# A change to a kernel

A Trainium2 kernel in Tile. Each change is traced through the code before it is run; then its result is given, and at the end why.

## The inputs

From the reference program:

~~~python
D_MODEL = 1024
BATCH = 1
SEQ = 512
DEPTH = 1
DEC_BATCH = 8
DEC_SEQ = 8
PAST_LEN = 4096
PAGE_SIZE = 128
D_MIX = D_MODEL
LRU_WIDTH = D_MIX // 2
LRU_HEADS = 8
LRU_HEAD_DIM = LRU_WIDTH // LRU_HEADS
LRU_C = 8.0
CONV_W = 4
POOL_WIDTH = D_MIX - LRU_WIDTH
POOL_WINDOWS = (2, 4, 8, 16)
POOL_GROUPS = len(POOL_WINDOWS)
POOL_GROUP_DIM = POOL_WIDTH // POOL_GROUPS
POOL_MAX = max(POOL_WINDOWS)
D_FF = 2816
MEM_LEN = 256
XA_HEADS = 4
XA_HEAD_DIM = D_MODEL // XA_HEADS
EPS = 1e-6
kernel_name = "hymba_rglru_pool_macaron_memxattn_step"
~~~

The reference program's inputs, by name, type and shape:

~~~text
x_prompt: float32 [1, 512, 1024]
x_sample: float32 [8, 8, 1024]
mem_prompt: float32 [1, 256, 1024]
state_conv: float32 [1, 8, 3, 512]
state_lru: float32 [1, 8, 512]
state_pool: float32 [1, 8, 15, 512]
cache_mem_k: float32 [1, 8, 256, 4, 256]
cache_mem_v: float32 [1, 8, 256, 4, 256]
ffn1_norm: float32 [1, 1024]
ffn1_w_gate: float32 [1, 1024, 2816]
ffn1_w_up: float32 [1, 1024, 2816]
ffn1_w_down: float32 [1, 2816, 1024]
mix_norm: float32 [1, 1024]
w_in: float32 [1, 1024, 1536]
conv_w: float32 [1, 4, 512]
conv_b: float32 [1, 512]
lru_wa: float32 [1, 8, 64, 64]
lru_ba: float32 [1, 512]
lru_wx: float32 [1, 8, 64, 64]
lru_bx: float32 [1, 512]
lru_lambda: float32 [1, 512]
pool_w: float32 [1, 4, 128, 128]
pool_scale: float32 [1, 512]
w_out: float32 [1, 1024, 1024]
xattn_norm: float32 [1, 1024]
mem_norm: float32 [1, 1024]
xattn_wq: float32 [1, 1024, 1024]
xattn_wk: float32 [1, 1024, 1024]
xattn_wv: float32 [1, 1024, 1024]
xattn_wo: float32 [1, 1024, 1024]
ffn2_norm: float32 [1, 1024]
ffn2_w_gate: float32 [1, 1024, 2816]
ffn2_w_up: float32 [1, 1024, 2816]
ffn2_w_down: float32 [1, 2816, 1024]
final_norm: float32 [1024]
~~~

## The kernel

This version passes the check below. Parts that the changes do not touch are left out, as marked.

~~~python
from collections import deque
from contextlib import ExitStack
import concourse.bass as bass
import concourse.tile as tile
from concourse import mybir
from concourse.masks import make_identity
from concourse._compat import with_exitstack
F32 = mybir.dt.float32
F32R = mybir.dt.float32r
AF = mybir.ActivationFunctionType
ALU = mybir.AluOpType
AX = mybir.AxisListType
PSUM = bass.MemoryType.PSUM
P = 128
DC = 8
TP, TS = 512, 64
T = TP + TS
HT = T // 2
# ... lines 19 to 21 left out
PLAIN = (16, 2), (18, 4)
NQ = DC // 2
TAIL = ((0, 320), (320, T))
WARM = 6
WRB, WSB = 6, 4
KP = DC // 2
N11, N12, N21, N22, T1, T2, T3 = range(7)
T4 = N12
LC = 4
NB, ST = 8, 8
CW = 4
CS = TP + CW - 1
CE = CS + NB * (ST + CW - 1)
CN = CE - (CW - 1)
LB, PB = 12, 4
PW = 15
PS = TP + PW
PE_ = PS + NB * (ST + PW)
WINS = (2, 4, 8, 16)
# ... lines 41 to 46 stand in the diff
    ("g1", 8), ("gm", 8), ("gx", 8), ("g2", 8), ("gf", 8), ("gk", 8),
    ("cw", 16), ("cb", 4), ("ba", 4), ("bx", 4), ("lam", 4), ("ps", 4), ("ic", 15),
):
    _C[_name] = _n
    _n += _w
NCONST = _n
NSTATE = LC * NB * 3 + LC * NB + LC * NB * PW
O_PC, O_SC = 0, 12
O_PL, O_SL = 108, 112
O_PP, O_SP = 144, 204
NSMALL = 684
@with_exitstack
def hybrid_step(ctx, tc, a):
    nc = tc.nc
    v, s, te = nc.vector, nc.scalar, nc.tensor
    const = ctx.enter_context(tc.tile_pool(name="const", bufs=1))
    wp = ctx.enter_context(tc.tile_pool(name="wp", bufs=WSB))
    rows = ctx.enter_context(tc.tile_pool(name="rows", bufs=2))
    now, ends = {}, {}
    def begin(name, **kw):
        cm = tc.tile_pool(name=name, reuse_waits="tile", **{"bufs": 1, **kw})
        now[name] = cm.__enter__()
        ends[name] = cm
        return now[name]
    def end(*names):
        for name in names:
            ends.pop(name).__exit__(None, None, None)
            now.pop(name)
    def f(ap):
        return ap.bitcast(F32)
    def halves(ap):
        return ap.rearrange("p (h n) -> p h n", h=2)
    def bank(name):
        return now["ps"].tile([P, 2, 512], F32, tag="ps", bufs=4, name=name)
    cst = const.tile([P, NCONST], F32, name="cst")
    nc.scalar.dma_start(cst, a["consts"])
    def col(name, i=0):
        c = _C[name] + i
        return cst[:, c:c + 1]
    x = const.tile([P, DC, T], F32, name="x")
    pair_ = const.tile([P, 2], F32, name="ones")
    ones, eps = pair_[:, 0:1], pair_[:, 1:2]
    v.memset(ones, 1.0 / (DC * P))
    v.memset(eps, EPS)
    ident = const.tile([P, P], F32, name="ident")
    make_identity(nc, ident)
# ... lines 93 to 102 stand in the diff
    def after_(i, j):
        tc.add_manual_dep(i.ins, j.ins.name, mybir.DependencyInfo(
            mybir.DependencyClass.NoSync, mybir.DependencyReason.DATA), reason="order")
    def mm(*args, **kw):
        i = te.matmul(*args, **kw)
        latest[0] = i.ins
        if "ff" in now:
            if chain[0] is not None:
                tc.add_manual_dep(i.ins, chain[0].name, mybir.DependencyInfo(
                    mybir.DependencyClass.NoSync, mybir.DependencyReason.DATA), reason="order")
            chain[0] = i.ins
        return i
    warm = now["ff"].tile([P, 512], F32, tag="u", bufs=2, name="warm")
    for _ in range(WARM):
# ... lines 117 to 124 left out
    def background(n=1):
        for _ in range(min(n, len(jobs) + len(added))):
# ... lines 127 to 138 left out
    def split(hi, lo, src, scale=None):
        if scale is None:
            i = cast[0] = s.copy(hi, src)
            if first[0] is not None:
                after_(i, first[0])
            return v.tensor_tensor(out=lo, in0=src, in1=f(hi), op=ALU.subtract)
        s.activation(hi, src, AF.Copy, scale=scale)
        return v.scalar_tensor_tensor(out=lo, in0=src, scalar=scale, in1=f(hi), op0=ALU.mult, op1=ALU.subtract)
    def panel(dram, n, m, name, behind=None, load_behind=None):
        raw = wp.tile([P, n, m], F32, tag="wr", bufs=WRB, name=f"wr_{name}")
        i = nc.sync.dma_start(raw, dram)
        if load_behind is not None:
            after_(i, load_behind)
        hi = wp.tile([P, n, m], F32R, tag="wh", name=f"wh_{name}")
        lo = wp.tile([P, n, m], F32R, tag="wl", name=f"wl_{name}")
        i = split(hi, lo, raw)
        if behind is not None:
            after_(i, behind)
        return hi, lo
    def mm3(out, w, xx, first, last):
        (wh, wl), (xh, xl) = w, xx
        steps = ((wh, xh), (wh, xl), (wl, xh))
        for i, (lhs, rhs) in enumerate(steps):
            for o, r in zip(out, rhs):
                mm(o, lhsT=lhs, rhs=r, start=first and i == 0, stop=last and i == 2)
    def outs(ps, n=HT):
        return [ps[:, h, :n] for h in range(2)]
    def project(ps, w, xx, order=range(DC), hs=(0, 1), first=True, last=True):
        order = list(order)
        for i, k in enumerate(order):
            mm3([ps[:, h, :HT] for h in hs], (w[0][:, k, :], w[1][:, k, :]),
                [[t[:, k, h * HT:(h + 1) * HT] for h in hs] for t in xx],
                first and i == 0, last and i == len(order) - 1)
    def operand(name, pool):
        return [pool.tile([P, DC, T], F32R, tag="A", bufs=2, name=f"{name}{i}") for i in "hl"]
    class Norm:
        def __init__(self, gain, name, pool):
            self.gain, self.name = gain, name
            self.xx = operand(name, pool)
            self.acc = rows.tile([P, T], F32, tag="acc", bufs=1, name=f"acc_{name}")
        def split(self, j):
            split(self.xx[0][:, j, :], self.xx[1][:, j, :], x[:, j, :], col(self.gain, j))
        def add(self, j):
            self.split(j)
            square_sum(self.acc, j)
        def start(self, ps):
            self.q = row_factor([self.acc], self.name, ps[:, 1, :])
        def rstd(self):
            return spread(self.q, self.name)
        def rstd_wide(self):
            return row_factor_wide(self.acc, self.name)
    def square_sum(acc, j, c0=0, c1=T):
        if j == 0:
            s.activation(acc[:, c0:c1], x[:, j, c0:c1], AF.Square)
        else:
            sq = rows.tile([P, T], F32, tag="sq", name="sq")[:, :c1 - c0]
            s.activation(sq, x[:, j, c0:c1], AF.Square)
            v.tensor_add(acc[:, c0:c1], acc[:, c0:c1], sq)
# ... lines 197 to 199 left out
    def row_factor(accs, name, ps, n=T, parts=2):
# ... lines 201 to 203 left out
        u, y, q = (rows.tile([P, 8], F32, tag=f"rf{i}", bufs=1, name=f"rf{i}_{name}")[:, :k] for i in range(3))
        for i, o in enumerate(offs):
            for j, part in enumerate(accs):
# ... lines 207 to 211 left out
    def rsqrt(q, u, y):
        v.reciprocal(q, y)
        v.scalar_tensor_tensor(out=y, in0=u, scalar=-0.5, in1=q, op0=ALU.mult, op1=ALU.mult)
        v.tensor_mul(y, y, q)
        return v.scalar_tensor_tensor(out=q, in0=y, scalar=1.5, in1=q, op0=ALU.add, op1=ALU.mult)
    def row_factor_wide(acc, name, n=T):
        h = n // 2
        ps = bank(f"mw_{name}")
        r = rows.tile([P, n], F32, tag=f"rstd{n}", bufs=1, name=f"rstd_{name}")
        parts_ = [rows.tile([P, T], F32R, tag="sq", name=f"acc{q}_{name}")[:, :n] for q in "hl"]
        split(*parts_, acc)
        for i in range(2):
            for k, q in enumerate(parts_):
                te.matmul(ps[:, i, :h], lhsT=mean, rhs=q[:, i * h:(i + 1) * h], start=k == 0, stop=k == 1)
        u, y = (rows.tile([P, T], F32, tag="sq", name=f"{q}_{name}")[:, :n] for q in ("var", "t"))
        v.tensor_scalar(halves(u), ps[:, :, :h], EPS, None, op0=ALU.add)
# ... lines 228 to 231 left out
        v.tensor_scalar(y, y, -0.5, 1.5, op0=ALU.mult, op1=ALU.add)
        v.tensor_mul(r, r, y)
        return r
    def spread(q, name, n=T):
        h = n // 2
        pr = bank(f"rs_{name}")
        for i, o in enumerate(blocks(n)):
            te.matmul(pr[:, o // h, o % h:o % h + P], lhsT=q[:, i:i + 1].to_broadcast([P, P]), rhs=ident,
                      start=True, stop=True)
        r = rows.tile([P, n], F32, tag=f"rstd{n}", bufs=1, name=f"rstd_{name}")
# ... lines 242 to 250 stand in the diff
            return self.xx[q][p // 2][:, p % 2, b, :]
        def split(self, j):
            b = N11 + 2 * (j % 2)
            hi, lo = (q[j // 4][:, j // 2 % 2, b:b + 2, :] for q in self.xx)
            split(hi, lo, halves(x[:, j, :]), ncol(self.gain, j))
        def sums(self, p, t):
            hi, lo = (q[p // 2][:, p % 2] for q in self.xx)
            c1, c2 = 2 * p, 2 * p + 1
            x11, x12 = (x[:, c1, h * HT:(h + 1) * HT] for h in range(2))
            x22 = x[:, c2, HT:]
            b = halves(rows.tile([P, T], F32, tag="sq", name=f"b_{self.name}{p}"))
            b12, b22 = b[:, 0, :], b[:, 1, :]
            t1, t2, t3 = (t[:, i, :] for i in range(3))
            s.activation(b12, x12, AF.Copy, scale=col(self.gain, c1))
            s.activation(b22, x22, AF.Copy, scale=col(self.gain, c2))
            v.scalar_tensor_tensor(out=t1, in0=x11, scalar=ncol(self.gain, c1), in1=b12, op0=ALU.mult, op1=ALU.add)
            v.tensor_sub(t2, b22, t1)
            v.tensor_sub(t3, b12, b22)
            split(hi[:, T1:T3 + 1, :], lo[:, T1:T3 + 1, :], t)
        def last(self, i, t):
            self.last_sum(i, t)
            self.last_split(i, t)
        def last_split(self, i, t):
            hi, lo = (q[i] for q in self.xx)
            split(hi[:, :, T4, :], lo[:, :, T4, :], t)
        def last_sum(self, i, t):
            hi, lo = (q[i] for q in self.xx)
            for k in range(2):
                c2 = 4 * i + 2 * k + 1
                v.scalar_tensor_tensor(out=t[:, k, :], in0=x[:, c2, :HT], scalar=col(self.gain, c2),
                                       in1=f(hi[:, k, T2, :]), op0=ALU.mult, op1=ALU.subtract)
            v.tensor_sub(t, t, f(lo[:, :, T2, :]))
    def product(out, w, n, b, start):
        for k in range(KP):
            for i, (qw, qx) in enumerate(((0, 0), (0, 1), (1, 0))):
                mm(out, lhsT=w(qw, k), rhs=n.part(qx, k, b), start=start and k == 0 and i == 0,
                   stop=k == KP - 1 and i == 2, skip_group_check=True)
    def ffn(name, n, fp, turn, plain, head=False):
        wstd, wgu, wq, wd = (a[f"{name}_{q}"] for q in ("s", "gu", "d", "dp"))
        def single(tag, nm_):
            return now["ff"].tile([P, 512], F32, tag=tag, bufs={"u": 2, "d": 4}.get(tag, 1), name=nm_)
        def small_tile(nm_):
            return fp.tile([P, HT], F32, tag="pc", bufs=2, name=nm_)
        def full_tile(nm_):
            return fp.tile([P, T], F32, tag="e", bufs=3, name=nm_)
        def raw_tile(nm_):
            return wp.tile([P, 2, KP, P], F32, tag="wr", bufs=WRB, name=nm_)
        def std(ps, w, ks):
            for k in ks:
                mm3(ps, (w[0][:, k, :], w[1][:, k, :]),
                    [[n.part(q, k // 2, N11 + 2 * (k % 2) + h) for h in range(2)] for q in range(2)],
# ... lines 302 to 306 left out
        def pieces(ps, sb):
            return [(q[:, :HT], sb[:, h * HT:(h + 1) * HT]) for h, q in enumerate(ps)]
        def cols(ps):
            return [q[:, :HT] for q in ps]
        def std_out(i, pg, pu):
            e = full_tile("e")
            for (p, q), (_, rr) in zip(pieces(pg, e), pieces(pg, r)):
# ... lines 314 to 316 left out
            for p, q in pieces(pu, e):
                v.scalar_tensor_tensor(out=q, in0=p, scalar=-1.0, in1=q, op0=ALU.mult, op1=ALU.mult)
            raw[i] = e
        raws, W = {}, {}
        out_ = [None]
        def parts_of(src, nm_):
            w = [wp.tile([P, 2, KP, P], F32R, tag=tag, name=f"{tag}_{nm_}") for tag in ("wh", "wl")]
            split(*w, src)
            if out_[0] is not None and nm_ == "e":
                after_(cast[0], out_[0])
            return [lambda q, k, i=i: w[q][:, i, k, :] for i in range(2)]
        def load_11(f, behind=None):
            if f < FFC:
                raws[f] = [raw_tile("r0")]
                i = nc.sync.dma_start(raws[f][0], wgu[f - plain, :, 0:2])
                if behind is not None:
                    after_(i, behind)
        def load_12(f, behind=None):
            if f < FFC:
                raws[f].append(raw_tile("r1"))
                i = nc.sync.dma_start(raws[f][1][:, 0], wgu[f - plain, :, 2])
                if behind is not None:
                    after_(i, behind)
        def sum_eh(f):
            if f < FFC:
                r0, r1 = raws[f]
                i = v.tensor_add(r1[:, 1], r0[:, 0], r0[:, 1])
                if head and f == plain:
                    after_(i, row_done)
                nc.gpsimd.dma_start(r0[:, 0], wgu[f - plain, :, 3], accum_op=ALU.add)
        def load_22(f):
            if f < FFC:
                raw22[f] = wp.tile([P, KP, P], F32, tag="wr", bufs=WRB, name="r22")
                nc.sync.dma_start(raw22[f], wgu[f - plain, :, 3])
        def prepare_e(f):
            if f < FFC:
                W[f] = {}
                W[f]["E"], W[f]["11"] = parts_of(raws[f][0], "e")
        def prepare_g(f):
            if f < FFC:
                r0, r1 = raws[f]
                v.tensor_add(r0[:, 1], r0[:, 1], r0[:, 0])
                v.tensor_add(r0[:, 0], r0[:, 1], r1[:, 0])
                W[f]["G"], W[f]["F"] = parts_of(r0, "g")
        def prepare_h(f):
            if f < FFC:
                W[f]["12"], W[f]["H"] = parts_of(raws.pop(f)[1], "h")
        def prepare_22(f):
            w = [wp.tile([P, KP, P], F32R, tag=tag, name=f"{tag}_22") for tag in ("wh", "wl")]
            split(*w, raw22.pop(f))
            W[f]["22"] = lambda q, k: w[q][:, k, :]
        steps = deque()
        panels = [(gi, j) for gi in range(len(PLAIN)) for j in range(DC)]
        fetched, wdown = {}, {}
        def fetch(i):
            if i < len(panels) and i not in fetched:
                gi, j = panels[i]
                c0, fg = PLAIN[gi]
                c0 -= PLAIN[0][0]
                fetched[i] = wp.tile([P, fg, P], F32, tag="wr", bufs=WRB, name=f"wr_d{j}")
                nc.sync.dma_start(fetched[i], wd[j, :, c0:c0 + fg, :])
        def make(i, pool=None):
            if i < len(panels) and i not in wdown:
# ... lines 380 to 384 left out
                    w = [pool.tile([P, PLAIN[gi][1], P], F32R, name=f"t{q}{j}") for q in "hl"]
                split(*w, fetched[i])
                wdown[i] = w
        def down(gi, after=None):
# ... lines 389 to 404 left out
                    add = rows.tile([P, T], F32, tag="sq", name="add")
# ... lines 406 to 484 left out
        def quick(g):
# ... lines 486 to 494 left out
            def s11(i):
                ensure(4 * i + 2)
                ps[i] = cols([single("d", q) for q in ("dU", "dC", "dA", "dD")])
                U, C, A, D = ps[i]
                put(i, "11", N11, U, True)
                s.copy(A, U)
            def sE(i):
                U, C, A, D = ps[i]
                put(i, "E", T1, C, True)
                t = halves(rows.tile([P, T], F32, tag="acc", bufs=1, name="add_e"))
# ... lines 505 to 508 left out
            def sF(i):
                ensure(4 * i + 3)
                U, C, A, D = ps[i]
                put(i, "F", T2, U, False)
                s.copy(D, U)
            def s12(i):
                U, C, A, D = ps[i]
                put(i, "12", N21, A, False)
                ps[i, 1] = rows.tile([P, T], F32, tag="sq", name="add_1")
                take(ps[i, 1][:, :HT], A, -1)
            def sH(i):
                ensure(4 * i + 4)
                U, C, A, D = ps[i]
                put(i, "H", T3, U, False)
                ps[i, 2] = rows.tile([P, T], F32, tag="sq", name="add_2")
                take(ps[i, 2][:, HT:], U, 1)
            def sG(i):
                ensure(4 * i + 5)
                U, C, A, D = ps[i]
# ... lines 528 to 531 left out
            def s22(i):
                U, C, A, D = ps[i]
# ... lines 534 to 571 left out
            ms = rows.tile([P, T], F32, tag="acc", bufs=1, name=f"ms_{n.name}")[:, :5]
# ... lines 573 to 595 left out
        for i, c0, m, o in moves:
# ... lines 597 to 631 left out
        before = None
        def fill():
            go(1)
        def finish_chunk(c):
            w, U, g = c
# ... lines 637 to 648 left out
        for f in range(plain, FFC):
            w = W[f]
            U, C, A = (single(tag, f"p{tag}")[:, :HT] for tag in "uca")
# ... lines 652 to 722 left out
        after = turn()
# ... lines 724 to 734 left out
        i = s.activation(rows.tile([P, T], F32, tag="acc", bufs=1, name="table")[:, :1], ones, AF.Sqrt)
        after_(i, cast[0])
        ws = [wdown[gi * DC + j] for j in range(DC)]
        acc = rows.tile([P, T], F32, tag="acc", bufs=1, name="acc_f")
# ... lines 739 to 748 left out
        for c0, c1 in TAIL:
            late = []
            for j in range(DC):
# ... lines 752 to 767 left out
                else:
                    sq = rows.tile([P, T], F32, tag="sq", name="sq")[:, :c1 - c0]
# ... lines 770 to 808 left out
    if True:
# ... lines 810 to 818 left out
        for c0, c1 in ((0, 2 * LC), (2 * LC, 3 * LC)):
            gw = wp.tile([P, c1 - c0, P], F32, tag="wr", bufs=WRB, name="gw")
# ... lines 821 to 825 left out
        c8, e1, t1, z, z2 = (tiny(q) for q in ("c8", "e1", "t1", "z", "z2"))
# ... lines 827 to 829 left out
        v.tensor_scalar(t1, t1, 0.0, None, op0=ALU.max)
# ... lines 831 to 868 left out
        def lru_in(c):
            u = mp.tile([P, CE], F32, tag="u", bufs=2, name=f"u{c}")
            g_.memset(u[:, 0:CW - 1], 0.0)
            g_.tensor_copy(seqs(u, CS, ST + CW - 1, 0, CW - 1), st_conv[:, c])
            evict(u, CW - 1, ST + CW - 1, CW - 1, ps["l", c])
            g_.tensor_copy(small_view(O_PC, c, 3), u[:, TP:TP + 3])
            g_.tensor_copy(small_view(O_SC, c, NB, 3), seqs(u, CS, ST + CW - 1, ST, 3))
            us[c] = u
        def lru_conv(c):
            u = us[c]
            uc = ltemp(f"uc{c}")
            s.activation(uc, u[:, 0:CN], AF.Identity, scale=col("cw", c), bias=col("cb", c))
            for k in range(1, CW):
                v.scalar_tensor_tensor(out=uc, in0=u[:, k:k + CN], scalar=col("cw", k * LC + c), in1=uc,
                                       op0=ALU.mult, op1=ALU.add)
            uch, ucl = ltemp(f"uch{c}", F32R), ltemp(f"ucl{c}", F32R)
            split(uch, ucl, uc)
            ucs[c] = uc, uch, ucl
        CH = CN // 2
        def lru_gates(c):
            uc, *ux = ucs[c]
            ri[c] = []
            for k, bias in ((0, "ba"), (LC, "bx")):
                pg = bank(f"pg{c}_{k}")
                mm3(outs(pg, CH), (gwh[:, k + c, :], gwl[:, k + c, :]),
                    [[q[:, h * CH:(h + 1) * CH] for h in range(2)] for q in ux], True, True)
                g = ltemp(f"ri{k}_{c}")
                s.activation(halves(g), pg[:, :, :CH], AF.Sigmoid, bias=col(bias, c))
                ri[c].append(g)
            v.tensor_mul(ri[c][1], ri[c][1], uc)
        def lru_scan(cs):
            for c in cs:
# ... lines 901 to 905 left out
                s.activation(m, aa, AF.Square)
                v.scalar_tensor_tensor(out=rg, in0=m, scalar=1.0, in1=rg, op0=ALU.add, op1=ALU.mult)
                v.tensor_scalar(rg, rg, -1.0, 0.0, op0=ALU.mult, op1=ALU.max)
                v.memset(seqs(aa, TP, ST + CW - 1, CW - 2, 1), 0.0)
                aas[c] = aa
            for c in cs:
# ... lines 912 to 914 left out
                v.tensor_copy(seqs(m, TP, ST + CW - 1, CW - 2, 1), st_lru[:, c, :].unsqueeze(2))
                v.tensor_tensor_scan(h, aas[c], m, 0.0, op0=ALU.mult, op1=ALU.add)
                g_.tensor_copy(small_view(O_PL, c, 1), h[:, TP - 1:TP])
                g_.tensor_copy(small_view(O_SL, c, NB, 1), seqs(h, TP, ST + CW - 1, ST + CW - 2, 1))
                hs[c] = h
        def pool_in(c):
            e = ptemp(PE_, f"pe{c}")
            g_.memset(e[:, 0:PW], 0.0)
            g_.tensor_copy(seqs(e, PS, ST + PW, 0, PW), st_pool[:, c])
            evict(e, PW, ST + PW, PW, ps["p", c])
            g_.tensor_copy(small_view(O_PP, c, PW), e[:, TP:TP + PW])
            g_.tensor_copy(small_view(O_SP, c, NB, PW), seqs(e, PS, ST + PW, ST, PW))
            es[c] = e
        def pool_delta(c):
            e, win = es[c], WINS[c]
            cur, n = e, 1
            while n < win:
                q = ptemp(PE_, f"pq{c}_{n}")
# ... lines 933 to 936 left out
            d = rows.tile([P, T], F32, tag="sq", name=f"pd{c}")
            v.scalar_tensor_tensor(out=d[:, :TP], in0=cur[:, PW:PS], scalar=1.0 / win, in1=e[:, PW:PS],
                                   op0=ALU.mult, op1=ALU.subtract)
            v.scalar_tensor_tensor(out=d[:, TP:].rearrange("p (b k) -> p b k", k=ST),
                                   in0=seqs(cur, PS, ST + PW, PW, ST), scalar=1.0 / win,
                                   in1=seqs(e, PS, ST + PW, PW, ST), op0=ALU.mult, op1=ALU.subtract)
            t = mp.tile([P, PW], F32, tag="pt", name=f"pt{c}")
            v.tensor_mul(t[:, :win - 1], cur[:, PW:PW + win - 1], cst[:, _C["ic"]:_C["ic"] + win - 1])
            v.tensor_sub(d[:, :win - 1], t[:, :win - 1], e[:, PW:PW + win - 1])
            split(*es[c], d)
        def pool_out(c):
            po = bank(f"po{c}")
            mm3(outs(po), (gwh[:, 2 * LC + c, :], gwl[:, 2 * LC + c, :]),
                [[q[:, h * HT:(h + 1) * HT] for h in range(2)] for q in es[c]], True, True)
            split(halves(yy[0][:, LC + c, :]), halves(yy[1][:, LC + c, :]), po[:, :, :HT], col("ps", c))
        def gate_in(c):
            gs[c] = ltemp(f"g{c}")[:, :T]
            return v.tensor_mul(halves(gs[c]), ps["g", c][:, :, :HT], halves(r))
        def gate_out(c):
            g = gs[c]
            v.tensor_mul(g[:, :TP], g[:, :TP], hs[c][:, :TP])
            q = g[:, TP:].rearrange("p (b k) -> p b k", k=ST)
            v.tensor_mul(q, q, seqs(hs[c], TP, ST + CW - 1, CW - 1, ST))
            split(yy[0][:, c, :], yy[1][:, c, :], g)
# ... lines 961 to 963 left out
        r = nm.rstd()
# ... lines 965 to 987 left out
        lru_gates(3)
        lru_scan((2, 3))
        pool_out(3)
        proj("g", 3)
        gate_in(3)
        for c in range(LC):
            i = s.activation(gs[c], gs[c], AF.Gelu_apprx_tanh)
            if c > 1:
                after_(i, roots[-1])
        for c in range(LC):
# ... lines 998 to 1018 stand in the diff
            project(*wos[j], yy, range(LC, DC), last=False)
            if j < 2:
                continue
            for i in range(3) if j == 2 else (j,):
# ... lines 1023 to 1028 stand in the diff
            if j == 5:
# ... lines 1030 to 1054 stand in the diff
            for k in range(DC):
# ... lines 1056 to 1083 stand in the diff
        c0 = 8 * ML
        pst = at[:, c0:c0 + 2 * ML].rearrange("p (g n) -> p g n", n=ML)
        pss = at[:, c0 + 2 * ML:c0 + 4 * ML].rearrange("p (g m n) -> p g m n", g=2, m=2)
        so = [at[:, c0 + (4 + i) * HD:c0 + (5 + i) * HD] for i in range(4)]
        def mem_v(h):
            ps = bank(f"v{h}")
            for half in range(2):
                w = panel(a["wv"][h, :, half * 4:half * 4 + 4, :], 4, HD, "v")
                for k in range(4):
                    kd = half * 4 + k
                    for m in range(2):
                        ms = slice(m * P, (m + 1) * P)
                        steps = ((mh, 0), (mh, 1), (ml, 0))
                        for i, (lhs, wi) in enumerate(steps):
                            te.matmul(ps[:, m, :HD], lhsT=lhs[:, kd, ms], rhs=w[wi][:, k, :],
                                      start=kd == 0 and i == 0, stop=kd == DC - 1 and i == 2)
            hs_ = slice(h * HD, (h + 1) * HD)
            split(vv[:, 0, :, hs_], vv[:, 1, :, hs_], ps[:, :, :HD])
            o = xtemp(2 * HD, f"vo{h}").rearrange("p (m n) -> p m n", m=2)
            return lambda: (v.tensor_copy(o, ps[:, :, :HD]), nc.scalar.dma_start(a["o_v"][:, :, hs_], o))
        def softmax(pt, ps, n, name):
            mx = xp.tile([P, 4], F32, tag="mx", bufs=2, name=f"mx{name}")
            sm = xp.tile([P, 4], F32, tag="sm", bufs=2, name=f"sm{name}")
            v.tensor_reduce(out=mx[:, :n], in_=ps, op=ALU.max, axis=AX.X)
            v.tensor_scalar(mx[:, :n], mx[:, :n], -(HD ** -0.5), None, op0=ALU.mult)
            for i in range(n):
                s.activation(pt[:, i, :], ps[:, i, :], AF.Exp, bias=mx[:, i:i + 1], scale=HD ** -0.5,
                             accum_out=sm[:, i:i + 1])
            v.reciprocal(sm[:, :n], sm[:, :n])
            for i in range(n):
                v.tensor_scalar(pt[:, i, :], pt[:, i, :], sm[:, i:i + 1], None, op0=ALU.mult)
        def prompt_scores(h):
            ps = bank(f"s{h}")
            pv = ps.rearrange("p a (b n) -> p (a b) n", n=ML)
            for t in range(4):
                tsl = slice(t * P, (t + 1) * P)
                for e in range(2):
                    j = 2 * h + e
                    mm3([pv[:, t, :]], (qq[0][:, j, tsl], qq[1][:, j, tsl]),
                        [[kk[:, 0, j, :]], [kk[:, 1, j, :]]], e == 0, e == 1)
            softmax(prob[h % 2], pv, 4, f"p{h}")
        pps = {}
        def prompt_turn(h):
            pt = prob[h % 2]
            tp = bank(f"t{h}")
# ... lines 1129 to 1135 stand in the diff
        def prompt_values(h):
            pp = pps[h]
            po = bank(f"o{h}")
            for e in range(2):
                j = 2 * h + e
                for m in range(2):
                    hs_ = slice(j * P, (j + 1) * P)
                    mm3([po[:, e, :]], (vv[:, 0, m, hs_], vv[:, 1, m, hs_]),
                        [[pp[:, 0, m, :]], [pp[:, 1, m, :]]], m == 0, m == 1)
                split(qq[0][:, j, :TP], qq[1][:, j, :TP], po[:, e, :])
        def sample_turn():
            tp = bank("st")
            for g in range(2):
                for m in range(2):
                    te.transpose(tp[:, g, m * P:(m + 1) * P], pst[:, g, m * P:(m + 1) * P], ident)
            v.tensor_copy(pss, tp[:, :, :2 * P].rearrange("p g (m n) -> p g m n", m=2))
        def sample_values(b):
            g, q = divmod(b, 4)
            ps = bank(f"sv{b}")
            for m in range(2):
                t = wp.tile([P, XH * HD], F32, tag=("wh", "wl")[m], name=f"cv{b}{m}")
                nc.sync.dma_start(t, a["cv"][b, m])
                for h in range(XH):
                    te.matmul(ps[h * 32:(h + 1) * 32, 0, :HD], lhsT=pss[:, g, m, q * 32:(q + 1) * 32],
                              rhs=t[:, h * HD:(h + 1) * HD], start=m == 0, stop=m == 1)
            s.copy(so[b % 4], ps[:, 0, :HD])
        def sample_back(b):
            for e in range(2):
                te.transpose(ot[:, e, (b % 4) * P:(b % 4 + 1) * P], so[b % 4][:, e * P:(e + 1) * P], ident)
        def sample_out(g):
            for e in range(2):
                for hl in range(XH):
                    src = ot[:, e, :].rearrange("p (b n) -> p b n", b=4)[:, :, hl * 40:hl * 40 + ST]
                    c0 = TP + g * 4 * ST
                    dst = [q[:, 2 * hl + e, c0:c0 + 4 * ST].rearrange("p (b k) -> p b k", k=ST) for q in qq]
                    split(dst[0], dst[1], src)
        wos = [None] * DC
        def ahead(j):
            wos[j] = wos[j] or (bank(f"xo{j}"), panel(a["wo"][j], DC, P, "x"))
        def out(j, ks, hs, first, last):
# ... lines 1176 to 1182 stand in the diff
        sample_turn()
        prompt_turn(0)
        copy()
        sample_values(0)
        for h in range(1, XH):
            sample_values(2 * h - 1)
            prompt_values(h - 1)
            if h == 2:
                ot = bank("ot0")
                for b in range(4):
                    sample_back(b)
# ... lines 1194 to 1196 left out
            if h < XH - 1:
                copy = mem_v(h + 1)
                prompt_turn(h)
                copy()
                if h == XH - 2:
                    first[0] = cast[0]
        sample_values(7)
        out(0, range(6), (0,), True, False)
        ot = bank("ot1")
        for b in range(4, 8):
            sample_back(b)
        sample_out(1)
        prompt_turn(3)
# ... lines 1210 to 1216 stand in the diff
                out(j, range(6), (1,), True, False)
                out(j, range(6, 8), (0, 1), False, True)
            else:
                out(j, range(8), (0, 1), True, True)
            if j < DC - 1:
                ahead(j + 1)
            ps = wos[j][0]
            v.tensor_add(halves(x[:, j, :]), ps[:, :, :HT], halves(x[:, j, :]))
            n2.add(j)
            if j % 2:
                n2.sums(j // 2, now["r1"].tile([P, 3, HT], F32, tag="A", bufs=2, name=f"t_n2{j}"))
    assert not jobs and not added
    end("r2", "r1", "ps")
    begin("ff", space=PSUM)
    def to_tail():
        end("s2")
        begin("tail")
    ffn("f2", n2, begin("f2", side="right"), to_tail, STD[1])
    end("f2", "tail", "ff")
_OUTS = {
    "o_y": (P, DC, T),
    "o_small": (P, NSMALL),
    "o_k": (P, DC, ML),
    "o_v": (P, 2, XH * HD),
}
def _inputs(i):
    import numpy as np
    def panels(w, m=P):
        k, n = w.shape
        return w.reshape(k // P, P, n // m, m).transpose(2, 1, 0, 3)
    def chunks(w):
        w = w.reshape(*w.shape[:-1], -1, P)
        return np.moveaxis(w, (-1, -2), (0, 1))
    def flat(w):
        return w.reshape(P, -1)
    i = {k: np.asarray(q) for k, q in i.items()}
    l0 = {k: q[0] for k, q in i.items() if not k.startswith(("x_", "mem_prompt", "final"))}
    out = {}
    xs = np.concatenate([i["x_prompt"][0], i["x_sample"].reshape(TS, DC * P)], axis=0)
    out["xT"] = chunks(xs)
    out["xs"] = xs
    out["memT"] = chunks(i["mem_prompt"][0])
    inv = np.broadcast_to(1.0 / np.arange(1, PW + 1, dtype=np.float32), (P, PW))
    out["consts"] = np.concatenate(
        [flat(chunks(q)) for q in (l0["ffn1_norm"], l0["mix_norm"], l0["xattn_norm"], l0["ffn2_norm"],
                                   i["final_norm"], l0["mem_norm"])]
        + [flat(chunks(l0["conv_w"]).transpose(0, 2, 1))]
        + [flat(chunks(l0[q])) for q in ("conv_b", "lru_ba", "lru_bx", "lru_lambda", "pool_scale")]
        + [inv], axis=1)
    out["states"] = np.concatenate(
        [flat(chunks(l0["state_conv"])), flat(chunks(l0["state_lru"])), flat(chunks(l0["state_pool"]))], axis=1)
# ... lines 1268 to 1273 left out
    gw = np.concatenate([diag(l0["lru_wa"]), diag(l0["lru_wx"]), l0["pool_w"]], axis=0)
    out["gw"] = gw.transpose(1, 0, 2)
    for n in (1, 2):
        gu = np.stack([panels(l0[f"ffn{n}_w_{q}"]) for q in ("gate", "up")], axis=1)
        m = STD[n - 1]
        out[f"f{n}_s"] = gu[:m]
        gu = gu[m:].reshape(FFC - m, 2, P, KP, 2, P).transpose(0, 2, 1, 4, 3, 5)
        out[f"f{n}_gu"] = gu.reshape(FFC - m, P, 4, KP, P)[:, :, [2, 0, 1, 3]]
        order = [2, 0, 1, 3] if n == 1 else [3, 0, 1, 2]
        wd, c = panels(l0[f"ffn{n}_w_down"]), 4 * FAST
        out[f"f{n}_dp"] = wd[:, :, c:]
        wd = wd[:, :, :c].reshape(NQ, 2, P, FAST, 2, 2, P).transpose(3, 0, 2, 1, 5, 4, 6)
# ... lines 1286 to 1292 stand in the diff
    ck = l0["cache_mem_k"].reshape(2, 4, ML, DC, P)
    out["ck"] = ck.transpose(0, 3, 4, 1, 2)
    out["cv"] = l0["cache_mem_v"].reshape(NB, 2, P, XH * HD)
    return {k: np.ascontiguousarray(q) for k, q in out.items()}
def _outputs(o):
    import numpy as np
    y = o["o_y"].transpose(2, 1, 0).reshape(T, DC * P)
    sm = o["o_small"]
    def rows_(lo, n, lead):
        q = sm[:, lo:lo + n].reshape(P, LC, *lead)
        return np.moveaxis(q, (0, 1), (-1, -2)).reshape(*lead, LC * P)
    k = o["o_k"].transpose(2, 1, 0).reshape(1, 1, ML, XH, HD)
    vv = o["o_v"].transpose(1, 0, 2).reshape(1, 1, ML, XH, HD)
    return (
        y[:TP].reshape(1, TP, DC * P), y[TP:].reshape(NB, ST, DC * P),
        rows_(O_PC, 12, (3,))[None, None], rows_(O_PL, 4, ())[None, None], rows_(O_PP, 60, (PW,))[None, None],
        k, vv,
        rows_(O_SC, 96, (NB, 3))[None], rows_(O_SL, 32, (NB,))[None], rows_(O_SP, 480, (NB, PW))[None],
# ... lines 1311 to 1325 left out
~~~

## The check

Each version is built for the chip and then run in the instruction-level simulator with its race detector on. The run must end, and the outputs must be finite and agree with the reference within bounds. A version can fail by a data race, a semaphore race, a deadlock, NaN or inf, wrong values, a read of memory that it has not written, or a refusal by the build. The simulator fills memory that was never written with NaN and refuses most reads of bytes that still belong to an earlier tile. Tile gives a tile its slot at its first write; tiles of one tag take their slots in the order in which the code first writes them, while other ready work may be reordered; a deadlock over slots is found when the kernel is built.

## Change 1, to the kernel above

~~~diff
--- before.py
+++ after.py
@@ -41,6 +41,7 @@
 ML = 256
 XH, HD = 4, 256
 EPS = 1e-6
+NEG = {"g1": 0, "g2": 1, "gx": 0}
 _C = {}
 _n = 0
 for _name, _w in (
@@ -93,10 +94,12 @@
     mean = const.tile([P, P], F32R, name="mean")
     v.tensor_scalar(mean, ident, 0.0, 1.0 / (DC * P), op0=ALU.mult, op1=ALU.add)
     neg = const.tile([P, 2, DC], F32, name="neg")
-    for i, name in enumerate(("g1", "g2")):
-        v.tensor_scalar(neg[:, i, :], cst[:, _C[name]:_C[name] + DC], -1.0, None, op0=ALU.mult)
+    def negate(*names):
+        for name in names:
+            v.tensor_scalar(neg[:, NEG[name], :], cst[:, _C[name]:_C[name] + DC], -1.0, None, op0=ALU.mult)
+    negate("g1", "g2")
     def ncol(name, i=0):
-        return neg[:, ("g1", "g2").index(name), i:i + 1]
+        return neg[:, NEG[name], i:i + 1]
     s.activation(rows.tile([P, T], F32, tag="acc", bufs=1, name="table")[:, :1], ones, AF.Sqrt)
     begin("ff", space=PSUM)
     chain, latest = [None], [None]
@@ -242,9 +245,9 @@
         s.copy(halves(r), pr[:, :, :h])
         return r
     class HalfNorm(Norm):
-        def __init__(self, gain, name, pool, acc=True):
+        def __init__(self, gain, name, pool, acc=True, tiles=None):
             self.gain, self.name = gain, name
-            self.xx = [[pool.tile([P, 2, 7, HT], F32R, tag="S", bufs=4, name=f"{name}{q}{i}") for i in range(2)]
+            self.xx = tiles or [[pool.tile([P, 2, 7, HT], F32R, tag="S", bufs=4, name=f"{name}{q}{i}") for i in range(2)]
                        for q in "hl"]
             self.acc = rows.tile([P, T], F32, tag="acc", bufs=1, name=f"acc_{name}") if acc else None
         def part(self, q, p, b):
@@ -998,21 +1001,31 @@
             gate_out(c)
     nc.sync.dma_start(a["o_small"], small)
     end("mix")
-    nx = Norm("gx", "nx", now["r1"])
-    xp = begin("xa")
+    negate("gx")
+    xl, xp = begin("xl"), begin("xa")
+    spare = [now["r1"].tile([P, DC * T], F32R, tag="A", bufs=2, name=f"nx{i}0") for i in "hl"]
+    nx = HalfNorm("gx", "nx", None, tiles=[
+        [q[:, :14 * HT].rearrange("p (a b n) -> p a b n", a=2, b=7),
+         xl.tile([P, 4096], F32R, tag="S", bufs=2, name=f"nx{i}1")[:, :14 * HT].rearrange(
+             "p (a b n) -> p a b n", a=2, b=7)] for i, q in zip("hl", spare)])
     if True:
         def xtemp(n, name):
-            return xp.tile([P, n], F32, tag="q", bufs=3, name=name)
-        mem = xp.tile([P, DC, ML], F32, tag="B8", bufs=3, name="mem")
-        nc.sync.dma_start(mem, a["memT"])
-        macc = xp.tile([P, ML], F32, name="macc")
+            return rows.tile([P, T], F32, tag="sq", name=name)[:, :n]
+        memh = [wp.tile([P, DC // 2, ML], F32, tag="wr", bufs=WRB, name=f"mem{i}") for i in range(2)]
+        mem = [memh[i // 4][:, i % 4, :] for i in range(DC)]
+        for i in range(2):
+            nc.sync.dma_start(memh[i], a["memT"][:, 4 * i:4 * i + 4, :])
+        macc = xp.tile([P, ML], F32, tag="macc", name="macc")
         def mem_square(j):
             if j == 0:
-                s.activation(macc, mem[:, j, :], AF.Square)
+                s.activation(macc, mem[j], AF.Square)
             else:
                 sq = rows.tile([P, ML], F32, tag="sq", name="msq")
-                s.activation(sq, mem[:, j, :], AF.Square)
+                s.activation(sq, mem[j], AF.Square)
                 v.tensor_add(macc, macc, sq)
+        def halves_sums(i):
+            t = wp.tile([P, 2, KP, P], F32, tag="wr", bufs=WRB, name=f"t_nx{i}").rearrange("p a k n -> p (a k n)")
+            nx.sums(i, t[:, :3 * HT].rearrange("p (a n) -> p a n", a=3))
         wos = []
         for j in range(DC):
             wos.append((bank(f"wo{j}"), panel(a["w_out"][j], DC, P, "o", freed if j else None)))
@@ -1023,6 +1036,8 @@
                 project(*wos[i], yy, range(LC), first=False)
                 v.tensor_add(halves(x[:, i, :]), wos[i][0][:, :, :HT], halves(x[:, i, :]))
                 nx.add(i)
+                if i in (1, 3):
+                    halves_sums(i // 2)
             for i in range(3 * j - 6, min(3 * j - 3, DC)):
                 mem_square(i)
             background()
@@ -1030,25 +1045,13 @@
                 mq = row_factor([macc], "mem", wos[j][0][:, 1, :], ML)
             if j == 6:
                 mr = spread(mq, "mem", ML)
-                mh, ml = (xp.tile([P, DC, ML], F32R, tag="B8", bufs=3, name=f"m{q}") for q in "hl")
+                mh, ml = (xp.tile([P, DC, ML], F32R, name=f"m{q}") for q in "hl")
                 for i in range(DC):
-                    v.scalar_tensor_tensor(out=mem[:, i, :], in0=mem[:, i, :], scalar=col("gk", i), in1=mr,
+                    v.scalar_tensor_tensor(out=mem[i], in0=mem[i], scalar=col("gk", i), in1=mr,
                                            op0=ALU.mult, op1=ALU.mult)
-                    split(mh[:, i, :], ml[:, i, :], mem[:, i, :])
-        z = xp.tile([P, NB, DC, 4 * ST], F32, name="z")
-        nc.gpsimd.memset(z, 0.0)
+                    split(mh[:, i, :], ml[:, i, :], mem[i])
         qq = operand("q", now["r2"])
         kk = xp.tile([P, 2, DC, ML], F32R, name="kk")
-        qs = {}
-        def query(j):
-            qs[j] = bank(f"q{j}")
-            project(qs[j], panel(a["wq"][j], DC, P, "q"), nx.xx)
-        def query_out(j):
-            q = xtemp(T, f"q{j}")
-            v.tensor_mul(halves(q), qs[j][:, :, :HT], halves(r))
-            split(qq[0][:, j, :TP], qq[1][:, j, :TP], q[:, :TP])
-            h = j // 2
-            v.tensor_copy(z[:, :, j, h * ST:(h + 1) * ST], q[:, TP:].rearrange("p (b k) -> p b k", k=ST))
         def mem_k(j):
             w = panel(a["wk"][j], DC, P, "k")
             ps = bank(f"k{j}")
@@ -1056,35 +1059,108 @@
                 mm3([ps[:, 0, :ML]], (w[0][:, k, :], w[1][:, k, :]), [[mh[:, k, :]], [ml[:, k, :]]],
                     k == 0, k == DC - 1)
             split(kk[:, 0, j, :], kk[:, 1, j, :], ps[:, 0, :ML])
-            o = xtemp(ML, f"ko{j}")
+            o = (xp if j % 2 else rows).tile([P, ML], F32, tag="macc" if j % 2 else f"rstd{ML}", bufs=1, name=f"ko{j}")
             s.copy(o, ps[:, 0, :ML])
             nc.scalar.dma_start(a["o_k"][:, j, :], o)
             return ps
-        def sample_scores(*js):
+        def sample_scores(js, **kw):
             for j in js:
-                for g in range(2):
-                    t = wp.tile([P, 4, ML], F32, tag=("wh", "wl")[g], name=f"ck{g}{j}")
+                for g, t in enumerate(keys(j, **kw)):
                     nc.sync.dma_start(t, a["ck"][g, j])
                     for b in range(4):
-                        te.matmul(sps[b * 32:(b + 1) * 32, g, :ML], lhsT=z[:, 4 * g + b, j, :], rhs=t[:, b, :],
-                                      start=j == 0, stop=j == DC - 1)
+                        te.matmul(sps[b * 32:(b + 1) * 32, g, :ML], lhsT=z[:, 4 * g + b, j % 2, :],
+                                  rhs=t[:, b, :], start=j == 0, stop=j == DC - 1)
+        def keys(j, tags=("wr", "wr")):
+            return [wp.tile([P, 4, ML], F32, tag=tag, bufs=WRB if tag == "wr" else WSB, name=f"ck{g}{j}")
+                    for g, tag in enumerate(tags)]
+        raws, W = {}, {}
+        def load_q(p):
+            if p < KP:
+                r0, r1 = (wp.tile([P, 2, KP, P], F32, tag="wr", bufs=WRB, name=f"q{i}_{p}") for i in "01")
+                r2 = wp.tile([P, KP, P], F32, tag="wr", bufs=WRB, name=f"q2_{p}")
+                nc.sync.dma_start(r0, a["wqs"][p, :, 0:2])
+                nc.sync.dma_start(r2, a["wqs"][p, :, 3])
+                nc.sync.dma_start(r1[:, 0], a["wqs"][p, :, 2])
+                raws[p] = r0, r1, r2
+        def pair_of(src, nm_):
+            w = [wp.tile([P, 2, KP, P], F32R, tag=tag, name=f"{tag}_q{nm_}") for tag in ("wh", "wl")]
+            split(*w, src)
+            return [lambda q, k, i=i: w[q][:, i, k, :] for i in range(2)]
+        def prepare_q(p, what):
+            if p >= KP:
+                return
+            r0, r1, r2 = raws[p]
+            w = W.setdefault(p, {})
+            if what == "e":
+                v.tensor_add(r1[:, 1], r0[:, 0], r0[:, 1])
+                v.tensor_add(r0[:, 0], r0[:, 0], r2)
+                w["E"], w["11"] = pair_of(r0, "e")
+            elif what == "g":
+                v.tensor_add(r0[:, 1], r0[:, 1], r0[:, 0])
+                v.tensor_add(r0[:, 0], r0[:, 1], r1[:, 0])
+                w["G"], w["F"] = pair_of(r0, "g")
+            elif what == "h":
+                w["12"], w["H"] = pair_of(r1, "h")
+            else:
+                t = [wp.tile([P, KP, P], F32R, tag=tag, name=f"{tag}_q22") for tag in ("wh", "wl")]
+                split(*t, r2)
+                w["22"] = lambda q, k: t[q][:, k, :]
+                del raws[p]
+        def query_out(q, j):
+            split(qq[0][:, j, :TP], qq[1][:, j, :TP], q[:, :TP])
+            h = j // 2
+            v.tensor_copy(z[:, :, j % 2, h * ST:(h + 1) * ST], q[:, TP:].rearrange("p (b k) -> p b k", k=ST))
+        def query(p):
+            w = W[p]
+            t0, t1 = bank(f"qu{p}"), bank(f"qc{p}")
+            U, A, C = t0[:, 0, :HT], t0[:, 1, :HT], t1[:, 0, :HT]
+            q0, q1 = (xtemp(T, f"q{2 * p + e}") for e in range(2))
+            product(U, w["11"], nx, N11, True)
+            s.copy(q0[:, :HT], U)
+            prepare_q(p, "h")
+            product(C, w["E"], nx, T1, True)
+            s.copy(q1[:, HT:], C)
+            prepare_q(p, "22")
+            if p:
+                sample_scores((2 * p - 2, 2 * p - 1))
+            product(U, w["F"], nx, T2, False)
+            s.copy(q0[:, HT:], U)
+            product(A, w["12"], nx, N21, True)
+            v.tensor_add(q0[:, :HT], A, q0[:, :HT])
+            product(U, w["H"], nx, T3, False)
+            v.tensor_add(q1[:, HT:], U, q1[:, HT:])
+            product(C, w["G"], nx, N22, False)
+            v.tensor_add(q0[:, HT:], C, q0[:, HT:])
+            nc.gpsimd.memset(z, 0.0)
+            v.scalar_tensor_tensor(out=q0, in0=q0, scalar=-1.0, in1=r, op0=ALU.mult, op1=ALU.mult)
+            query_out(q0, 2 * p)
+            prepare_q(p + 1, "e")
+            prepare_q(p + 1, "g")
+            product(U, w["22"], nx, T4, False)
+            v.tensor_mul(q1[:, HT:], q1[:, HT:], r[:, HT:])
+            v.tensor_mul(q1[:, :HT], U, r[:, :HT])
+            query_out(q1, 2 * p + 1)
+            load_q(p + 2)
         for j in range(DC):
             mem_k(j)
             if j == 2:
                 r = nx.rstd_wide()
+            if j in (1, 3):
+                halves_sums(j // 2 + 2)
+            if j == 4:
+                load_q(0)
+            if j == 6:
+                prepare_q(0, "e")
+            if j > 5:
+                nx.last(j - 6, halves(rows.tile([P, T], F32, tag="sq", name=f"t4_nx{j}")))
+        load_q(1)
+        prepare_q(0, "g")
         sps = bank("ss")
-        for j in range(DC):
-            query(j)
-            query_out(j)
-            if j and j % 2 == 0:
-                sample_scores(j - 2, j - 1)
+        z = rows.tile([P, T], F32, tag="acc", bufs=1, name="z")[:, :2 * NB * 4 * ST].rearrange(
+            "p (b e k) -> p b e k", b=NB, e=2)
+        for p in range(KP):
+            query(p)
         vv = now["r1"].tile([P, 2, 2, XH * HD], F32R, tag="A", bufs=2, name="vv")
-        at = now["r1"].tile([P, DC * T], F32, tag="A", bufs=2, name="at")
-        prob = [at[:, i * 4 * ML:(i + 1) * 4 * ML].rearrange("p (t n) -> p t n", n=ML) for i in range(2)]
-        c0 = 8 * ML
-        pst = at[:, c0:c0 + 2 * ML].rearrange("p (g n) -> p g n", n=ML)
-        pss = at[:, c0 + 2 * ML:c0 + 4 * ML].rearrange("p (g m n) -> p g m n", g=2, m=2)
-        so = [at[:, c0 + (4 + i) * HD:c0 + (5 + i) * HD] for i in range(4)]
         def mem_v(h):
             ps = bank(f"v{h}")
             for half in range(2):
@@ -1129,7 +1205,7 @@
             for m in range(2):
                 for t in range(4):
                     te.transpose(tp[:, m, t * P:(t + 1) * P], pt[:, t, m * P:(m + 1) * P], ident)
-            pp = xp.tile([P, 2, 2, TP], F32R, tag="B8", bufs=3, name=f"pp{h}")
+            pp = xl.tile([P, 2, 2, TP], F32R, tag="S", bufs=2, name=f"pp{h}")
             for m in range(2):
                 split(pp[:, 0, m], pp[:, 1, m], tp[:, m])
             pps[h] = pp
@@ -1176,7 +1252,13 @@
             ahead(j)
             project(*wos[j], qq, ks, hs, first, last)
         mem_v(0)()
-        sample_scores(DC - 2, DC - 1)
+        sample_scores((DC - 2, DC - 1), tags=("wh", "wl"))
+        at = now["r1"].tile([P, DC * T], F32, tag="A", bufs=2, name="at")
+        prob = [at[:, i * 4 * ML:(i + 1) * 4 * ML].rearrange("p (t n) -> p t n", n=ML) for i in range(2)]
+        c0 = 8 * ML
+        pst = at[:, c0:c0 + 2 * ML].rearrange("p (g n) -> p g n", n=ML)
+        pss = at[:, c0 + 2 * ML:c0 + 4 * ML].rearrange("p (g m n) -> p g m n", g=2, m=2)
+        so = [at[:, c0 + (4 + i) * HD:c0 + (5 + i) * HD] for i in range(4)]
         softmax(pst, sps[:, :, :ML], 2, "s")
         prompt_scores(0)
         copy = mem_v(1)
@@ -1210,7 +1292,7 @@
         out(1, range(6), (0,), True, False)
         prompt_values(3)
         first[0] = None
-        end("xa")
+        end("xa", "xl")
         n2 = HalfNorm("g2", "n2", begin("s2"))
         for j in range(DC):
             if j < 2:
@@ -1286,7 +1368,8 @@
         out[f"f{n}_d"] = wd.reshape(FAST, NQ, P, 4, 2, P)[:, :, :, order]
     out["w_in"] = panels(l0["w_in"])
     out["w_out"] = panels(l0["w_out"])
-    out["wq"] = panels(l0["xattn_wq"])
+    q = panels(l0["xattn_wq"]).reshape(KP, 2, P, KP, 2, P).transpose(0, 2, 1, 4, 3, 5)
+    out["wqs"] = q.reshape(KP, P, 4, KP, P)[:, :, [2, 0, 1, 3]]
     out["wk"] = panels(l0["xattn_wk"])
     out["wv"] = panels(l0["xattn_wv"], HD)
     out["wo"] = panels(l0["xattn_wo"])
~~~

### Trace

1. The hunks, in order.
- `NEG` maps `gx` to row 0 of `neg`, shared with `g1`; `negate` fills rows on demand.
- `HalfNorm` accepts ready tiles.
- `nx` becomes a `HalfNorm` on two tag `A` tiles of `r1` and two tag `S` tiles of a new pool `xl`. `xtemp` moves to `sq` (2 slots), `mem` to two `wr` tiles (6 slots).
- `halves_sums` takes a `wr` tile at i = 1, 3.
- `mh`, `ml` get their own tags; the old `z` and `query` go.
- `ko` moves to tags `macc`/`rstd256`; cached keys to `wr`; a seven-product `query`; `z` on tag `acc`.
- `pp` moves to `S`; `at` and its views move after `mem_v(0)()`; `xl` ends with `xa`; host `wqs` replaces `wq`.

2. Is row 0 of `neg` overwritten early? `negate("gx")` stands after `end("mix")`, past the first FFN, and before any `nx.add`. Later `ncol("g2")` reads row 1. Tile orders the write after earlier reads.

3. Shapes. 14·288 = 4032 fits 4608 (`spare`) and 4096 (`S`). `t[:, :864]` fits 1024. `z` uses 2·8·32 = 512 of 576 columns. `pp` is 2048 floats, inside an `S` slot.

4. Who writes the `nx` blocks? `add(0..7)` writes N11..N22. `sums` runs for p = 0, 1 in the `w_out` loop and for p = 0//2+2 = 2 (j = 1) and 3 (j = 3) in the `mem_k` loop. `last(0)`, `last(1)` at j = 6, 7 overwrite N12 with T4; `query` never reads N12 in its old meaning. All blocks exist before `query(0)`.

5. Algebra. `panels(wq)` reshaped gives index 2e+s (e output parity, s input parity); order [2,0,1,3] puts W(e1,s0), W(e0,s0), W(e0,s1), W(e1,s1). Call them c, a, b, d; r0 = (c, a), r1[0] = b, r2 = d. With X the gained input: N = −X, T1 = X12−X11, T2 = X22−X12+X11, T3 = X12−X22, T4 = X21−T2.
- "e": H = c+a, E = c+d, 11 = a. "g": F = a+c+d, G = a+b+c+d.
- The needed identity: q0[:HT] = −(aX11+bX21), times −r, is right.
- q0[HT:] = −aX11 + F·T2 + E·T1 − G·X22. X11: −a+F−E = 0. X12: −F+E = −a. X22: F−G = −b. Right after the −1.
- q1[HT:] = E·T1 − aX11 + F·T2 + H·T3. X11: 0. X12: E−F+H = c. X22: F−H = d. Right.
- U finally = −aX11 + F·T2 + H·T3 + d·T4. X11: −a+F−d = c. X12: −F+H+d = 0. X22: F−H−d = 0. X21: d. Right.
The signs H = c+a and E = c+d close all four.

6. PSUM. U and A are `t0[:, 0]` and `t0[:, 1]`, separate 2 KiB banks, so A's `start=True` does not clear U's bits; the Trainium skill, "PSUM — Partial Sum Buffer", says the clear covers one bank only and that a synchronised read in mid-group is allowed. Live `ps` tiles: `sps`, t0, t1, three of four; `sps` is first written inside `query(1)`.

7. `z` on `acc` (1 slot): `nx.acc` is last read in `rstd_wide` at j = 2. The first write is `nc.gpsimd.memset(z, 0.0)` in `query(0)`, SBUF and legal. In `query(p)` the scores for 2p−2, 2p−1 read `z` before the memset. `n2.acc` follows the last scores at (6, 7).

8. `sq` slots. `rstd_wide` holds two at a time, and q0, q1 take both in `query`; `prepare_q`, `sample_scores` and `query_out` take none. q0 of p+1 waits for `query_out(q0, 2p)`, which needs nothing later. Lines 228 to 231 are left out.

9. `wr` slots in the `w_out` loop. `memh` holds two until j = 6; each `t_nx` is freed by its own `split`; panels cycle through the rest. `background()` is left out.

10. `wr` slots in the queries. Held: q·_0 (three, from j = 4), panels k5..k7 passing, then `load_q(1)`: six. `query(0)` frees r1, r2 by "h", "22" (r0 by "g"), frees r0 of p = 1, and `load_q(2)` takes three: five held. In `query(1)`, "h" and "22" free two before four key tiles arrive beside three held: three free slots, the fourth waits for the first key matmuls, which need only `z`. `load_q(3)` follows the same way; p = 3 holds nothing extra. No cycle.

11. `wh`/`wl` (4 slots each). Pair e0 is held from j = 6, k7 passes, then g0, h0, 22_0: four. e1 waits for e0, freed after the E product; g1 waits for the first of g0 and h0 to be freed, after the G or the H product, both issued before it. h1 takes the other's slot, 22_1 waits for `product(U, w["22"])` of p = 0, earlier on TensorE. The final keys use `bufs=WSB`, the pool default.

12. Tag `A` of `r1` (2 slots): `spare` h, l live to the end of `query(3)`; `vv` and `at` are first written afterwards. Whether earlier `A` tiles, or `yy`, hold these slots during the `w_out` loop lies in lines left out; the old `Norm` took two `A` tiles of the same size at the same place.

13. The move of `at`. The fifth hunk region removes `at`, `prob`, `c0`, `pst`, `pss`, `so` after `vv` and re-creates them after `mem_v(0)()`. The kernel listing still prints `c0 = 8 * ML`, `pst`, `pss`, `so` outside the diff-marked lines, but the diff shows them as removed lines, so no use of `at` precedes its definition. `prob`, `pst`, `pss`, `so` are read in closures first called after the new definitions.

14. `ko`: odd j uses `macc`, default one slot, `bufs=1` matching; `macc` is released by `row_factor` at j = 5. Even j uses `rstd256`, released after the last `mr` read at j = 6. Each output DMA reads what `s.copy` wrote.

15. Space per partition. Removed from `xa`: `B8` 24576, `z` 8192, `q` 3·2304 = 6912, total 39680 B. Added: `mh`, `ml` 16384, `xl` 32768, total 49152 B. Growth 9472 B. New `xa`+`xl`: 1024 + 16384 + 16384 + 32768 and small `mx`, `sm`, about 66.7 KB. The following phase places `s2` of 4·16128 = 64512 B beside the same `r1`, `r2` after `end("xa", "xl")`, so the new peak exceeds that one by roughly 2.2 KB. The `mix` pool and `wp` maxima are left out, so the total cannot be formed.

16. Pool ending: `begin("xl"), begin("xa")` then `end("xa", "xl")` is reverse order.

17. Weighing. The algebra, slot cycles and first writes all close. The open item is SBUF space in step 15, a possible refusal that the printed lines do not decide. The riskiest new access is the reuse of `z` between query pairs, closed by `sample_scores((2 * p - 2, 2 * p - 1))` standing before `nc.gpsimd.memset(z, 0.0)`. The forecast is a pass, with a build refusal for space as the next most likely outcome.

Verdict before the run: it passes the check (chance of passing: 62 in 100).

### Result

The version passed the check.

## Why change 1 passed

A near version deadlocked:

~~~text
DeadlockException: Deadlock detected!
Tile wr_k_6995 (needed by I-6996, InstDMACopy from kernel.py::152) is waiting for a slot of tag 'wr' of pool 'wp' (bufs=6); all of that tag's slots are held by q0_0_6948, q0_1_6989, q1_0_6949, q1_1_6990, q2_0_6950, q2_1_6991.
If the tiles on a line above must be live at the same time, raise bufs= for their tag or give some of them another tag.
  line 1413, in kernel: with tile.TileContext(nc) as tc:
~~~

From that version to this one (the hunks that bear on the fault; 7 others are left out):

~~~diff
--- before.py
+++ after.py
@@ -1161,19 +1150,16 @@
             if j == 4:
                 load_q(0)
-            if j == 5:
-                load_q(1)
             if j == 6:
                 prepare_q(0, "e")
+            if j > 5:
+                nx.last(j - 6, halves(rows.tile([P, T], F32, tag="sq", name=f"t4_nx{j}")))
+        load_q(1)
         prepare_q(0, "g")
         sps = bank("ss")
+        z = rows.tile([P, T], F32, tag="acc", bufs=1, name="z")[:, :2 * NB * 4 * ST].rearrange(
+            "p (b e k) -> p b e k", b=NB, e=2)
         for p in range(KP):
             query(p)
         vv = now["r1"].tile([P, 2, 2, XH * HD], F32R, tag="A", bufs=2, name="vv")
-        at = now["r1"].tile([P, DC * T], F32, tag="A", bufs=2, name="at")
-        prob = [at[:, i * 4 * ML:(i + 1) * 4 * ML].rearrange("p (t n) -> p t n", n=ML) for i in range(2)]
-        c0 = 8 * ML
-        pst = at[:, c0:c0 + 2 * ML].rearrange("p (g n) -> p g n", n=ML)
-        pss = at[:, c0 + 2 * ML:c0 + 4 * ML].rearrange("p (g m n) -> p g m n", g=2, m=2)
-        so = [at[:, c0 + (4 + i) * HD:c0 + (5 + i) * HD] for i in range(4)]
         def mem_v(h):
             ps = bank(f"v{h}")
~~~

The tightest place is tag `wr` of pool `wp`, which has six slots (`WRB`). Each `load_q` takes three, and every `mem_k(j)` needs one more for the `raw` tile of `panel`. The rule comes from the message and from Tile's slot order: a tile waits while its tag's slots are held, and tiles of one tag are first written in code order.

In the near version `if j == 5: load_q(1)` followed `if j == 4: load_q(0)`. The message lists exactly those six holders, `q0_0_6948` to `q2_1_6991`, while `wr_k_6995` waits, the `raw` tile of the panel of `mem_k(6)`, the next `wr` tile that the code writes after `load_q(1)`. Each holder's last read is a `split` in `prepare_q` that writes new `wh`/`wl` tiles. The code writes those after the `wh_k`/`wl_k` of `mem_k(6)`, which need the waiting `raw` tile. That closes the cycle. It was found at the build, so no program existed.

This version puts `load_q(1)` after the `mem_k` loop. During `mem_k(5)` to `mem_k(7)` only three slots are held and three serve the panels. When `load_q(1)` brings the count to six, `prepare_q(0, "g")`, `"h"` and `"22"` free the tiles of p = 0 without asking for `wr`, and the next `wr` request is `load_q(2)`. Behaviour on a chip: not run.

The trace in hindsight. Step 10 decided it: three `wr` slots held while "panels k5..k7" pass, six only after `load_q(1)`, then five; the counts hold. Step 17 named `z` as riskiest, although the near deadlock points at `wr`. Step 13's "fifth hunk region" is false: the removal of `at` is in the seventh hunk of change 1, its return in the ninth. Step 4's "0//2+2" is 1//2+2 for j = 1, still 2. The algebra of step 5 and the 9472 B growth of step 15 recount correctly. Steps 8, 9, 12 and 15 rested on left-out lines; the build and run settle the space doubt and those slot doubts.

To carry over. When a prefetch that holds several tiles of one tag is placed inside a loop that also draws on that tag, count the held slots at each trip against `bufs`. If they fill the tag, check that the instructions that free them do not stand behind the waiting tile in another tag's write order.
